# Ordering of the ScalarE sum-of-squares passes that share one scratch area in the RMS-norm statistics

A Trainium2 kernel in raw Bass, reviewed for correctness before it was run.

## The reference

~~~python
import jax, jax.numpy as jnp
from jax import lax
import numpy as np
D_MODEL = 1024
BATCH = 1
SEQ = 256
DEPTH = 2
CHUNK = 64
PLE_DIM = 256
EPS = 1e-6
NEG_INF = -1e30
RET_HEADS = 4
RET_QK_DIM = 64
RET_V_DIM = 128
RET_ROPE_THETA = 10000.0
CA_HEADS = 8
CA_HEAD_DIM = 64
CA_BACK_CHUNKS = 8
CA_MAX_REL = 128
SW_Q_HEADS = 16
SW_KV_HEADS = 2
SW_HEAD_DIM = 64
SW_WINDOW = 128
SW_BACK_CHUNKS = SW_WINDOW // CHUNK - 1
ROPE_THETA = 500000.0
ROPE_DIM = SW_HEAD_DIM // 4
MOE_GROUPS = 4
MOE_EXPERTS_PER_GROUP = 4
MOE_TOP_K = 2
MOE_D_FF = 512
N_EVEN = (DEPTH + 1) // 2
N_ODD = DEPTH // 2
EVEN_IN_WIDTH = 2 * RET_HEADS * RET_QK_DIM + 2 * RET_HEADS * RET_V_DIM + 3 * CA_HEADS * CA_HEAD_DIM
EVEN_MIX_WIDTH = RET_HEADS * RET_V_DIM + CA_HEADS * CA_HEAD_DIM
ODD_IN_WIDTH = (SW_Q_HEADS + 2 * SW_KV_HEADS) * SW_HEAD_DIM
ODD_MIX_WIDTH = SW_Q_HEADS * SW_HEAD_DIM
kernel_name = "hybrid_streaming_retention_chunkattn_swa_hmoe"
def rms_norm(x, w):
    xf = x.astype(jnp.float32)
    y = xf * lax.rsqrt(jnp.mean(xf * xf, axis=-1, keepdims=True) + EPS)
    return (y * w.astype(jnp.float32)).astype(x.dtype)
def rope(x, pos, rot_dim, theta):
    half = rot_dim // 2
    inv = theta ** (-jnp.arange(half, dtype=jnp.float32) / half)
    ang = pos.astype(jnp.float32)[:, None] * inv[None, :]
    cos = jnp.cos(ang)[None, :, None, :]
    sin = jnp.sin(ang)[None, :, None, :]
    xr = x[..., :rot_dim].astype(jnp.float32)
    x1, x2 = xr[..., :half], xr[..., half:]
    rot = jnp.concatenate([x1 * cos - x2 * sin, x2 * cos + x1 * sin], axis=-1).astype(x.dtype)
    return jnp.concatenate([rot, x[..., rot_dim:]], axis=-1)
def chunk_band(t, n_back):
    b, s = t.shape[:2]
    nc = s // CHUNK
    rest = t.shape[2:]
    tc = t.reshape((b, nc, CHUNK) + rest)
    pad = jnp.zeros((b, n_back, CHUNK) + rest, t.dtype)
    tp = jnp.concatenate([pad, tc], axis=1)
    idx = jnp.arange(nc)[:, None] + jnp.arange(n_back + 1)[None, :]
    band = tp[:, idx]
    return band.reshape((b, nc, (n_back + 1) * CHUNK) + rest)
def band_mask(nc, n_back):
    valid = (jnp.arange(nc)[:, None] + jnp.arange(n_back + 1)[None, :]) >= n_back
    return jnp.repeat(valid, CHUNK, axis=1)
def retention_chunkwise(q, k, v):
    b, s, h, dk = q.shape
    dv = v.shape[-1]
    nc = s // CHUNK
    log_g = jnp.log(1.0 - 2.0 ** (-5.0 - jnp.arange(h, dtype=jnp.float32)))
    idx = jnp.arange(CHUNK, dtype=jnp.float32)
    intra_decay = jnp.exp(log_g[:, None, None] * jnp.abs(idx[:, None] - idx[None, :]))
    q_decay = jnp.exp(log_g[None, :] * (idx[:, None] + 1.0))
    k_decay = jnp.exp(log_g[:, None] * (CHUNK - 1.0 - idx[None, :]))
    chunk_decay = jnp.exp(log_g * CHUNK)
    qc = q.astype(jnp.float32).reshape(b, nc, CHUNK, h, dk)
    kc = k.astype(jnp.float32).reshape(b, nc, CHUNK, h, dk) * (dk ** -0.5)
    vc = v.astype(jnp.float32).reshape(b, nc, CHUNK, h, dv)
    scores = jnp.einsum('bnihd,bnjhd->bnhij', qc, kc) * intra_decay[None, None]
    inner = jnp.einsum('bnhij,bnjhe->bnihe', scores, vc)
    kv = jnp.einsum('bnjhd,bnjhe,hj->bnhde', kc, vc, k_decay)
    def step(state, kv_n):
        return chunk_decay[None, :, None, None] * state + kv_n, state
    init = jnp.zeros((b, h, dk, dv), jnp.float32)
    _, states = lax.scan(step, init, jnp.moveaxis(kv, 1, 0))
    states = jnp.moveaxis(states, 0, 1)
    cross = jnp.einsum('bnihd,bnhde->bnihe', qc, states) * q_decay[None, None, :, :, None]
    return (inner + cross).reshape(b, s, h, dv)
def chunk_relbias_attention(q, k, v, rel_bias):
    b, s, h, d = q.shape
    nc = s // CHUNK
    band = (CA_BACK_CHUNKS + 1) * CHUNK
    qc = q.reshape(b, nc, CHUNK, h, d)
    kb = chunk_band(k, CA_BACK_CHUNKS)
    vb = chunk_band(v, CA_BACK_CHUNKS)
    sc = jnp.einsum('bnihd,bnjhd->bnhij', qc, kb).astype(jnp.float32) * (d ** -0.5)
    dist = jnp.arange(CHUNK)[:, None] + CA_BACK_CHUNKS * CHUNK - jnp.arange(band)[None, :]
    bucket = jnp.clip(dist, -CA_MAX_REL, CA_MAX_REL) + CA_MAX_REL
    bias = rel_bias[:, bucket].astype(jnp.float32)
    sc = sc + bias[None, None]
    mask = band_mask(nc, CA_BACK_CHUNKS)
    sc = jnp.where(mask[None, :, None, None, :], sc, NEG_INF)
    pr = jax.nn.softmax(sc, axis=-1).astype(v.dtype)
    o = jnp.einsum('bnhij,bnjhd->bnihd', pr, vb)
    return o.reshape(b, s, h * d)
def sliding_window_sink_attention(q, k, v, sinks):
    b, s, hq, d = q.shape
    hkv = k.shape[2]
    g = hq // hkv
    nc = s // CHUNK
    qc = q.reshape(b, nc, CHUNK, hkv, g, d)
    kb = chunk_band(k, SW_BACK_CHUNKS)
    vb = chunk_band(v, SW_BACK_CHUNKS)
    sc = jnp.einsum('bnikgd,bnjkd->bnkgij', qc, kb).astype(jnp.float32) * (d ** -0.5)
    mask = band_mask(nc, SW_BACK_CHUNKS)
    sc = jnp.where(mask[None, :, None, None, None, :], sc, NEG_INF)
    sink_col = jnp.broadcast_to(sinks.astype(jnp.float32).reshape(hkv, g)[None, None, :, :, None, None],
                                sc.shape[:-1] + (1,))
    pr = jax.nn.softmax(jnp.concatenate([sc, sink_col], axis=-1), axis=-1)[..., :-1].astype(v.dtype)
    o = jnp.einsum('bnkgij,bnjkd->bnikgd', pr, vb)
    return o.reshape(b, s, hq * d)
def even_mixer(h, pos, w_in, ret_gn, rel_bias, w_out):
    b, s, _ = h.shape
    proj = h @ w_in
    widths = [RET_HEADS * RET_QK_DIM, RET_HEADS * RET_QK_DIM, RET_HEADS * RET_V_DIM,
              RET_HEADS * RET_V_DIM, CA_HEADS * CA_HEAD_DIM, CA_HEADS * CA_HEAD_DIM,
              CA_HEADS * CA_HEAD_DIM]
    splits = [int(c) for c in np.cumsum(widths)[:-1]]
    rq, rk, rv, rg, aq, ak, av = jnp.split(proj, splits, axis=-1)
    rq = rope(rq.reshape(b, s, RET_HEADS, RET_QK_DIM), pos, RET_QK_DIM, RET_ROPE_THETA)
    rk = rope(rk.reshape(b, s, RET_HEADS, RET_QK_DIM), pos, RET_QK_DIM, RET_ROPE_THETA)
    rv = rv.reshape(b, s, RET_HEADS, RET_V_DIM)
    ro = retention_chunkwise(rq, rk, rv)
    mu = jnp.mean(ro, axis=-1, keepdims=True)
    var = jnp.mean(jnp.square(ro - mu), axis=-1, keepdims=True)
    ro = ((ro - mu) * lax.rsqrt(var + EPS)).reshape(b, s, RET_HEADS * RET_V_DIM)
    ro = ro * ret_gn.astype(jnp.float32)
    ret_out = (jax.nn.silu(rg.astype(jnp.float32)) * ro).astype(h.dtype)
    aq = aq.reshape(b, s, CA_HEADS, CA_HEAD_DIM)
    ak = ak.reshape(b, s, CA_HEADS, CA_HEAD_DIM)
    av = av.reshape(b, s, CA_HEADS, CA_HEAD_DIM)
    att_out = chunk_relbias_attention(aq, ak, av, rel_bias)
    return jnp.concatenate([ret_out, att_out], axis=-1) @ w_out
def odd_mixer(h, pos, w_qkv, b_qkv, sinks, w_out, b_out):
    b, s, _ = h.shape
    proj = h @ w_qkv + b_qkv
    qw = SW_Q_HEADS * SW_HEAD_DIM
    kw = SW_KV_HEADS * SW_HEAD_DIM
    q, k, v = jnp.split(proj, [qw, qw + kw], axis=-1)
    q = rope(q.reshape(b, s, SW_Q_HEADS, SW_HEAD_DIM), pos, ROPE_DIM, ROPE_THETA)
    k = rope(k.reshape(b, s, SW_KV_HEADS, SW_HEAD_DIM), pos, ROPE_DIM, ROPE_THETA)
    v = v.reshape(b, s, SW_KV_HEADS, SW_HEAD_DIM)
    o = sliding_window_sink_attention(q, k, v, sinks)
    return o @ w_out + b_out
def hierarchical_moe(h, w_group, b_group, w_router, b_router, w_gate, w_up, w_down):
    b, s, d = h.shape
    t = h.reshape(b * s, d)
    g_logits = (t @ w_group).astype(jnp.float32) + b_group.astype(jnp.float32)
    g_prob = jax.nn.softmax(g_logits, axis=-1)
    g_idx = jnp.argmax(g_logits, axis=-1)
    g_w = jnp.max(g_prob, axis=-1)
    g_onehot = jax.nn.one_hot(g_idx, MOE_GROUPS, dtype=jnp.float32)
    e_logits = jnp.einsum('td,dge->tge', t, w_router).astype(jnp.float32) + b_router.astype(jnp.float32)
    e_sel = jnp.einsum('tge,tg->te', e_logits, g_onehot)
    top_v, top_i = lax.top_k(e_sel, MOE_TOP_K)
    top_w = jax.nn.softmax(top_v, axis=-1)
    e_gate = jnp.sum(jax.nn.one_hot(top_i, MOE_EXPERTS_PER_GROUP, dtype=jnp.float32) * top_w[..., None], axis=1)
    gates = g_onehot[:, :, None] * (g_w[:, None] * e_gate)[:, None, :]
    out = jnp.zeros_like(t)
    for gi in range(MOE_GROUPS):
        hg = jnp.einsum('td,edf->tef', t, w_gate[gi])
        hu = jnp.einsum('td,edf->tef', t, w_up[gi])
        act = jax.nn.silu(hg) * hu * gates[:, gi, :, None].astype(t.dtype)
        out = out + jnp.einsum('tef,efd->td', act, w_down[gi])
    return out.reshape(b, s, d)
def setup_inputs(seed: int = 0) -> dict:
    key = jax.random.key(seed)
    ks = jax.random.split(key, 24)
    def nrm(k, shape, fan_in):
        return jax.random.normal(k, shape, jnp.float32) * (fan_in ** -0.5)
    def gain(k, shape):
        return 1.0 + 0.05 * jax.random.normal(k, shape, jnp.float32)
    G, E, F = MOE_GROUPS, MOE_EXPERTS_PER_GROUP, MOE_D_FF
    return {
        "x": jax.random.normal(ks[0], (BATCH, SEQ, D_MODEL), jnp.float32),
        "p": jax.random.normal(ks[1], (DEPTH, BATCH, SEQ, PLE_DIM), jnp.float32),
        "norm_mix": gain(ks[2], (DEPTH, D_MODEL)),
        "norm_ffn": gain(ks[3], (DEPTH, D_MODEL)),
        "norm_ple": gain(ks[4], (DEPTH, D_MODEL)),
        "final_norm": gain(ks[5], (D_MODEL,)),
        "even_w_in": nrm(ks[6], (N_EVEN, D_MODEL, EVEN_IN_WIDTH), D_MODEL),
        "even_ret_gn": gain(ks[7], (N_EVEN, RET_HEADS * RET_V_DIM)),
        "even_rel_bias": 0.2 * jax.random.normal(ks[8], (N_EVEN, CA_HEADS, 2 * CA_MAX_REL + 1), jnp.float32),
        "even_w_out": nrm(ks[9], (N_EVEN, EVEN_MIX_WIDTH, D_MODEL), EVEN_MIX_WIDTH),
        "odd_w_qkv": nrm(ks[10], (N_ODD, D_MODEL, ODD_IN_WIDTH), D_MODEL),
        "odd_b_qkv": 0.02 * jax.random.normal(ks[11], (N_ODD, ODD_IN_WIDTH), jnp.float32),
        "odd_sinks": 0.5 * jax.random.normal(ks[12], (N_ODD, SW_Q_HEADS), jnp.float32),
        "odd_w_out": nrm(ks[13], (N_ODD, ODD_MIX_WIDTH, D_MODEL), ODD_MIX_WIDTH),
        "odd_b_out": 0.02 * jax.random.normal(ks[14], (N_ODD, D_MODEL), jnp.float32),
        "moe_w_group": nrm(ks[15], (DEPTH, D_MODEL, G), D_MODEL),
        "moe_b_group": 0.01 * jax.random.normal(ks[16], (DEPTH, G), jnp.float32),
        "moe_w_router": nrm(ks[17], (DEPTH, D_MODEL, G, E), D_MODEL),
        "moe_b_router": 0.01 * jax.random.normal(ks[18], (DEPTH, G, E), jnp.float32),
        "moe_w_gate": nrm(ks[19], (DEPTH, G, E, D_MODEL, F), D_MODEL),
        "moe_w_up": nrm(ks[20], (DEPTH, G, E, D_MODEL, F), D_MODEL),
        "moe_w_down": nrm(ks[21], (DEPTH, G, E, F, D_MODEL), F),
        "ple_w_proj": nrm(ks[22], (DEPTH, PLE_DIM, D_MODEL), PLE_DIM),
        "ple_w_gate": nrm(ks[23], (DEPTH, D_MODEL, D_MODEL), D_MODEL),
    }
def reference(x, p, norm_mix, norm_ffn, norm_ple, final_norm,
              even_w_in, even_ret_gn, even_rel_bias, even_w_out,
              odd_w_qkv, odd_b_qkv, odd_sinks, odd_w_out, odd_b_out,
              moe_w_group, moe_b_group, moe_w_router, moe_b_router,
              moe_w_gate, moe_w_up, moe_w_down, ple_w_proj, ple_w_gate):
    pos = jnp.arange(x.shape[1])
    h = x
    for i in range(DEPTH):
        hn = rms_norm(h, norm_mix[i])
        if i % 2 == 0:
            j = i // 2
            mix = even_mixer(hn, pos, even_w_in[j], even_ret_gn[j], even_rel_bias[j], even_w_out[j])
        else:
            j = i // 2
            mix = odd_mixer(hn, pos, odd_w_qkv[j], odd_b_qkv[j], odd_sinks[j], odd_w_out[j], odd_b_out[j])
        h = h + mix
        h = h + hierarchical_moe(rms_norm(h, norm_ffn[i]), moe_w_group[i], moe_b_group[i],
                                 moe_w_router[i], moe_b_router[i],
                                 moe_w_gate[i], moe_w_up[i], moe_w_down[i])
        gate = jax.nn.sigmoid(rms_norm(h, norm_ple[i]) @ ple_w_gate[i])
        h = h + gate * (p[i] @ ple_w_proj[i])
    return rms_norm(h, final_norm)
_drawn_inputs = setup_inputs
def setup_inputs(seed=0):
    import zlib
    import numpy as np
    out = dict(_drawn_inputs(seed))
    spreads = {}
    factors = {'norm_ple': 3.366,
     'odd_b_qkv': 2.683,
     'odd_sinks': 8.0,
     'moe_b_group': 4.276,
     'moe_b_router': 7.79}
    for name, (base, spread) in spreads.items():
        noise = np.random.default_rng([zlib.crc32(name.encode()), seed]).standard_normal(out[name].shape)
        drawn = base * np.exp(spread * noise) if base else spread * noise
        out[name] = __import__('jax').numpy.asarray(drawn.astype(out[name].dtype))
    for name, factor in factors.items():
        out[name] = (out[name] * factor).astype(out[name].dtype)
    return out
~~~

## The kernel before

This version failed with a data race:

~~~text
RaceCondition: Single-core race (core 0)
WRITE(normalised) without proper synchronization with prior op WRITE(normalised) which is Activation instruction #2, but this WRITE is only synchronized with Activation instructions through #0.
Prior Instruction I-2905 : ACT Activation wait:S[x0_landed]>=16 out=[dt.float32@normalised_set+1024:[[4096, 128], [1, 1024]], dt.float32@norm_stats_set:[[42, 128], [1, 1]]] in=[dt.float32@residual_set:[[2048, 128], [1, 1024]], 0, 1, 0] func=ActivationFunctionType.Square  update:S[squares_ready]++1
Current Instruction I-2907 : ACT Activation wait:S[x1_landed]>=16 out=[dt.float32@normalised_set+1024:[[4096, 128], [1, 1024]], dt.float32@norm_stats_set+1:[[42, 128], [1, 1]]] in=[dt.float32@residual_set+1024:[[2048, 128], [1, 1024]], 0, 1, 0] func=ActivationFunctionType.Square  update:S[squares_ready]++1
~~~

Parts that the change does not touch are left out, as marked.

~~~python
from contextlib import ExitStack
import numpy as np
import concourse.bass as bass
from concourse import mybir
F32 = mybir.dt.float32
F32R = mybir.dt.float32r
I32 = mybir.dt.int32
ALU = mybir.AluOpType
ACT = mybir.ActivationFunctionType
AX = mybir.AxisListType
P = 128
D = 1024
KD = D // P
SEQ = 256
TT = SEQ // P
EPS = 1e-6
NEG = -1e30
CHUNK = 64
RH, RV = 4, 128
CH = 8
HD = 64
SH, SKV = 16, 2
ROT = 16
MAXREL = 128
REL_W = 3 * P - 1
G, E = 4, 4
NE = G * E
FF = 512
KF = FF // P
PD = 256
BLK = 64
SLOTS = 2 * SEQ
LAST = SLOTS - BLK
MAXOV = 8
NSLOT = 9
UN = 4096
# ... lines 37 to 41 left out
SCRATCH = (15, 16, 17)
DMAS = {**{n: 1 for n in range(120)}, **{n: 0 for n in (6, 7, 8, 11, 67, 68)}, U_HALVES0: 2, U_OUT1: 2, U_OUT1 + 1: 2}
C_ID, C_LOW, C_ONE, C_M0, C_M1 = 0, 128, 256, 384, 512
C_COSR, C_SINR, C_COSO, C_SINO, C_REV, C_PM = 704, 832, 960, 992, 1024, 1028
C_N = 1029
# ... lines 47 to 84 left out
OV_STEPS = {"products": ["gate_up", "turned", "y", "scattered"],
# ... lines 86 to 90 left out
def build(nc, x, p, norm_mix, norm_ffn, norm_ple, final_norm, even_w_in, even_ret_gn, even_rel_bias, even_w_out,
# ... lines 92 to 96 left out
    with ExitStack() as ctx:
        def sb(name, shape, dt=F32):
            return ctx.enter_context(nc.sbuf_tensor(name, shape, dt))
        named = {}
        def sem(name):
            if name not in named:
                named[name] = ctx.enter_context(nc.semaphore(name))
            return named[name]
        W = sb("weights", [P, NSLOT, UN])
        H = sb("residual", [P, TT, D])
        XB = sb("normalised", [P, 2 * TT * D])
        C = sb("constants", [P, C_N])
        NW = sb("norm_weights", [P, 6, KD])
        GN = sb("ret_gn", [P, 4])
        WR = sb("router_weights", [P, 2, KD, 20])
        BR = sb("router_bias", [P, 2, 20])
        SK = sb("sinks", [P, SH])
        ST = sb("norm_stats", [P, 7, 6])
        NSK = sb("minus_sinks", [P, SH])[:, :]
        HALF = sb("minus_half", [P, 8])
        RT = sb("router_temps", [P, 480])
        TBL = sb("block_table", [1, 17 + 2 * MAXOV], I32)
        with nc.sbuf_tensor("arena", [P, 7936], F32) as AR:
            pass
        with nc.sbuf_tensor("rows_split", [P, 2, TT, D], F32R) as HL:
            pass
        XE = sb("expert_rows", [P, 2, KD, BLK])
        YS = sb("expert_outputs", [P, 2, FF])
        GRIDS = sb("block_grids", [P, 4, 128])
        XO = sb("overflow_rows", [P, KD, BLK])[:, :, :]
        sb("rows_split_rest", [P, 1024])
        PHT = sb("gather_onehots", [P, TT, SLOTS], F32R)
        SROW = sb("token_slots", [P, 2, SEQ])[:, :, :]
        WROW = sb("token_gates", [P, 2, SEQ])[:, :, :]
        PT2 = sb("scatter_onehots", [P, 2, SEQ])
        PTMP = sb("first_onehots", [P, SEQ])[:, :]
        ACTT = sb("hidden_turned", [P, KF, BLK])[:, :, :]
        TH, AG, US = (sb(name, [P, 256])[:, :] for name in ("gate_tanh", "gate_silu", "hidden"))
        SM = RT[:, 80:144].rearrange("p (n h) -> p n h", n=4)
        ES = RT[:, 144:176].rearrange("p (t h) -> p t h", t=TT)
        B = [ctx.enter_context(nc.psum_tensor(f"bank{n}", [P, 512], F32)) for n in range(8)]
        XT = XB[:, TT * D:2 * TT * D].rearrange("p (k s) -> p k s", k=KD)
# ... lines 139 to 141 left out
        SCR = W[:, 6:8, :].rearrange("p n u -> p (n u)")
        AQT = ar(0, 1024).rearrange("p (c s) -> p c s", c=4)
        AKT = ar(1024, 2048).rearrange("p (c s) -> p c s", c=4)
        AV = ar(2048, 3072).rearrange("p (t n) -> p t n", t=TT)
        RT4 = ar(3072, 4096).rearrange("p (c s) -> p c s", c=4)
        RVV = ar(4096, 5120).rearrange("p (t n) -> p t n", t=TT)
        GATE = ar(5120, 6144).rearrange("p (t n) -> p t n", t=TT)
        MIXA = ar(6144, 7168).rearrange("p (t n) -> p t n", t=TT)
        RET = W[:, 8, 0:1024].rearrange("p (t n) -> p t n", t=TT)
        RP0 = ar(0, 1024).rearrange("p (h s) -> p h s", h=RH)
        RP1 = ar(1024, 1536).rearrange("p (h s) -> p h s", h=RH)
        STG = [XB[:, n * 1024:(n + 1) * 1024].rearrange("p (t n) -> p t n", t=TT) for n in range(2)]
        REL = AR[0:CH, 7168:7168 + 768]
        TOEP = ar(0, 2048)
        FLIP = ar(2048, 2048 + P)
        BIAS = SCR[:, 0:2048].rearrange("p (h s) -> p h s", h=CH)
        DEC = SCR[:, 2048:3072].rearrange("p (h s) -> p h s", h=RH)
        SC0 = [SCR[:, 3072 + 512 * n:3584 + 512 * n] for n in range(2)]
        PT0 = [SCR[:, 4096 + 512 * n:4608 + 512 * n] for n in range(2)]
        RRO = SCR[:, 5120:6144].rearrange("p (t n) -> p t n", t=TT)
        RTB = SCR[:, 6144:7168].rearrange("p (t n) -> p t n", t=TT)
        THR = SCR[:, 7168:8192].rearrange("p (t n) -> p t n", t=TT)
        BNS = RT[:, 0:48].rearrange("p (t h n) -> p t h n", t=TT, h=RH)
        BNA = RT[:, 48:64].rearrange("p (t h n) -> p t h n", t=TT, h=RH)
        BNE = RT[:, 64:72]
        BNR = RT[:, 72:80]
# ... lines 168 to 170 left out
        KV = ar(2048, 2560).rearrange("p (t n) -> p t n", t=TT)
        KDUP = ar(2560, 3072).rearrange("p (t g r n) -> p t g r n", t=TT, g=SKV, r=2)
        RB1 = ar(3072, 3648).rearrange("p (t h n) -> p t h n", t=TT, h=SH + SKV)
        VM = ar(3648, 3776)
        BQ = ar(3840, 5120)
        BO = ar(3840, 4864)
# ... lines 177 to 180 left out
        JUNK = XB[:, 1024:2048]
        XS = XB[:, 0:KD * SLOTS].rearrange("p (k s) -> p k s", k=KD)
        IOTA = XB[:, 2048:2048 + SLOTS]
        TMP = XB[:, 2560:3584].rearrange("p (t s) -> p t s", t=TT)
        PH = PHT[:, :, :]
        HSP = [HL[:, part] for part in range(2)]
        GRID = [GRIDS[:, n, :] for n in range(4)]
        PINT = ar(3072, 3584).rearrange("p (k s) -> p k s", k=2)
        PIN = ar(3584, 4096).rearrange("p (t n) -> p t n", t=TT)
        THG = ar(0, 2048).rearrange("p (t n) -> p t n", t=TT)
        FW = ar(4096, 5120)
        OUTB = ar(5120, 7168).rearrange("p (t n) -> p t n", t=TT)
# ... lines 193 to 305 left out
        def _(pool):
# ... lines 307 to 354 left out
            for t in range(TT):
                pool.wait_ge(sem("hT_ready"), 2 * (2 * 3 + t) + 2)
                pool.wait_ge(sem("squares_ready"), 2 * 3 + t + 1)
                pool.tensor_tensor(H[:, t, :], H[:, t, :], BO, ALU.add).then_inc(sem("bo_added"), 1)
            power(4)
# ... lines 360 to 363 left out
        def _(pe):
# ... lines 365 to 515 left out
            def experts(l, u0):
# ... lines 517 to 532 left out
                M = RT[:, 100:132].rearrange("p (t e) -> p t e", t=TT)
# ... lines 534 to 570 left out
                    for f in range(KF):
                        for half in range(2):
                            mm = pe.matmul(B[7][half * BLK:(half + 1) * BLK, :], ACTT[:, 2 * (f % 2) + f // 2, :],
                                           wd[:, f, half * 512:(half + 1) * 512], start=(f == 0), stop=(f == KF - 1))
                    return mm
                def scatter(par, start, t, stop=False):
                    for half in range(2):
                        r = slice(half * BLK, (half + 1) * BLK)
                        mm = pe.matmul(B[2 * t + half][:, :], PT2[r, par, tok(t)], YS[r, par, :], start=start, stop=stop)
                    return mm
                def wait_unit(n):
                    s, w = landed(n)
                    pe.wait_ge(s, w)
                def step(e):
                    def v(after=0):
                        return NE * l + e + after
                    if e < NE:
                        pe.wait_ge(sem("xe_ready"), v(1))
                        if v() >= 2:
                            pe.wait_ge(sem("act_ready"), v(-1))
                        n = u0 + 3 * e
                        wait_unit(n)
                        wait_unit(n + 1)
                        gate_up(B[4 + e % 2], XE[:, e % 2], n % NSLOT).then_inc(sem("gate_up_ready"), 1)
                    if e >= 1:
                        pe.wait_ge(sem("act_ready"), v())
                        if v() >= 2:
                            pe.wait_ge(sem("actt_ready"), v(-1))
                        turned_back().then_inc(sem("act_turned"), 1)
                    if e in (3, 5):
                        k = (e - 3) // 2
                        pe.wait_ge(sem("p_landed"), 16 * (l + 1))
                        if k:
                            pe.wait_ge(sem("pT_copied"), 2 * l + 1)
                        for t in range(TT):
                            mm = pe.transpose(B[6][:, SEQ + t * P:SEQ + (t + 1) * P], PIN[:, t, k * P:(k + 1) * P], ident)
                        mm.then_inc(sem("pT_ready"), 1)
                    if e >= 2:
                        pe.wait_ge(sem("pt2_ready"), v(-1))
                        pe.wait_ge(sem("ys_ready"), v(-1))
                        scatter(e % 2, e == 2, 0)
                        scatter(e % 2, e == 2, 1).then_inc(sem("sc_done"), 1)
                    if e >= 1:
                        wait_unit(u0 + 3 * (e - 1) + 2)
                        pe.wait_ge(sem("actt_ready"), v())
                        if v() >= 2:
                            pe.wait_ge(sem("ys_ready"), v(-1))
                        down(unit(u0 + 3 * (e - 1) + 2).rearrange("p (k d) -> p k d", k=KF)).then_inc(sem("y_ready"), 1)
                for e in range(NE + 1):
                    step(e)
                pe.wait_ge(sem("table_ready"), 2 * l + 2)
                novf = pe.value_load(TBL[0:1, 16:17], min_val=0, max_val=MAXOV - 1)
                with pe.If(novf > 0):
                    pe.drain().then_inc(ov_sem(l, "used"), 1)
                    with pe.Fori(0, novf) as b:
                        pe.wait_ge(ov_sem(l, "landed"), b * 48 + 48)
                        ov_wait(pe, l, b, "rows")
                        gate_up(B[4], XO, 0).then_inc(ov_sem(l, "products"), 1)
                        ov_wait(pe, l, b, "act")
                        pe.matmul(B[7][:, :], PT2[:, 1, 0:P], YS[:, 1, :], start=True, stop=True)
                        turned_back().then_inc(ov_sem(l, "products"), 1)
                        ov_wait(pe, l, b, "hidden")
                        down(W[:, 2, :].rearrange("p (k d) -> p k d", k=KF)).then_inc(ov_sem(l, "products"), 1)
                        ov_wait(pe, l, b, "y_out")
                        ov_wait(pe, l, b, "onehots")
                        scatter(0, False, 0)
                        scatter(0, False, 1).then_inc(ov_sem(l, "products"), 1)
                        pe.drain().then_inc(ov_sem(l, "used"), 1)
                pe.wait_ge(sem("pt2_ready"), NE * (l + 1))
                pe.wait_ge(sem("ys_ready"), NE * (l + 1))
                for t in range(TT):
                    scatter(1, False, t, stop=True).then_inc(sem("moe_ready"), 1)
            def ple(l, gate, halves):
                kn = 3 * l + 2
                def p_product(t):
                    pe.wait_ge(sem("h_updates"), h_done(kn - 1, t))
                    pe.wait_ge(sem("pT_copied"), 2 * l + 2)
                    s, v = landed(halves)
                    pe.wait_ge(s, v)
                    wp = unit(halves)[:, 0:2 * D].rearrange("p (k n) -> p k n", k=2)
                    for half in range(2):
                        for k in range(2):
                            mm = pe.matmul(B[2 * t + half][:, :], PINT[:, k, tok(t)], wp[:, k, half * 512:(half + 1) * 512],
                                           start=(k == 0), stop=(k == 1))
                    mm.then_inc(sem("pp_ready"), 1)
                transposes(kn, 0, (4, 5))
                p_product(0)
                transposes(kn, 1, (6, 7))
                xt_ready(kn, 0)
                project_rows(gate, 0, 4, "pg_ready")
                project_rows(gate + 1, 0, 5, "pg_ready")
                p_product(1)
                xt_ready(kn, 1)
                project_rows(gate, 1, 6, "pg_ready")
                if l == 0:
                    transposes(3, 0, (0, 1))
                project_rows(gate + 1, 1, 7, "pg_ready")
            experts(0, U_MOE0)
            ple(0, U_GATE0, U_HALVES0)
            def turn_q(t, banks):
                pe.wait_ge(sem("q1_rotated"), t + 1)
                for half in range(2):
                    for c in range(4):
                        mm = pe.transpose(B[banks[half]][:, tok(c)], Q1[:, t, (4 * half + c) * P:(4 * half + c + 1) * P], ident)
                    mm.then_inc(sem("q1_turned"), 1)
            def turn_k(t, bank):
                pe.wait_ge(sem("q1_rotated"), t + 1)
                for g in range(SKV):
                    mm = pe.transpose(B[bank][:, tok(g)], KDUP[:, t, g].rearrange("p r n -> p (r n)"), ident)
                mm.then_inc(sem("k1_turned"), 1)
            def scores1(n):
                t, g, heads = odd_group(n)
                pe.wait_ge(sem("k1T_copied"), t + 1)
                pe.wait_ge(sem("q1T_by_dve"), t + 1)
                pe.wait_ge(sem("q1T_by_act"), t + 1)
                if n >= 2:
                    pe.wait_ge(sem("s1_exp"), 4 * (n - 1))
                for i, h in enumerate(heads):
                    r = slice(64 * (h % 2), 64 * (h % 2) + 64)
                    if t == 0:
                        mm = pe.matmul(B[4 + n % 2][:, tok(i)], Q1T[r, h // 2, 0:P], K1T[r, g, 0:P], start=True, stop=True)
                    else:
                        pe.matmul(B[4 + n % 2][0:64, tok(i)], Q1T[r, h // 2, P:P + 64], K1M[r, g, :], start=True, stop=True)
                        mm = pe.matmul(B[4 + n % 2][64:P, tok(i)], Q1T[r, h // 2, P + 64:SEQ], K1T[r, g, P:SEQ],
                                       start=True, stop=True)
                mm.then_inc(sem("s1_ready"), 1)
            def probs1(n):
                pe.wait_ge(sem("p1_scaled"), n + 1)
                if n >= 2:
                    pe.wait_ge(sem("pt1_copied"), n - 1)
                for i in range(4):
                    mm = pe.transpose(B[2 + n % 2][:, tok(i)], SC1[n % 2][:, tok(i)], ident)
                mm.then_inc(sem("pt1_ready"), 1)
            def values1(n):
                t, g, heads = odd_group(n)
                pe.wait_ge(sem("pt1_copied"), n + 1)
                half, cols = slice(64 * g, 64 * g + 64), slice(P + 64 * g, P + 64 * g + 64)
                if t == 0:
                    pe.wait_ge(sem("qkv_added"), 6)
                    mm = pe.matmul(B[heads[0] % 2][half, :], KV[:, 0, cols], PT1[n % 2], start=True, stop=True)
                else:
                    pe.wait_ge(sem("values_mixed"), 2)
                    dst, prob = quad(B[6 + heads[0] % 2])[half], PT1[n % 2].rearrange("p (h q) -> p h q", h=4)
                    pe.matmul(dst[:, :, 0:64], VM[:, 64 * g:64 * g + 64], prob[:, :, 0:64], start=True, stop=True)
                    mm = pe.matmul(dst[:, :, 64:P], KV[:, 1, cols], prob[:, :, 64:P], start=True, stop=True)
                mm.then_inc(sem("pv1_ready"), 1)
            def mixed(t):
                pe.wait_ge(sem("mix1T_by_dve"), t + 1)
                pe.wait_ge(sem("mix1T_by_act"), t + 1)
            xt_ready(3, 0)
            project_rows(U_QKV, 0, 4, "qkv_ready")
            transposes(3, 1, (2, 3))
            project_rows(U_QKV + 1, 0, 5, "qkv_ready")
            project_rows(U_HALVES0, 0, 0, "qkv_ready", width=256, first=2 * D)
            xt_ready(3, 1)
            project_rows(U_QKV, 1, 6, "qkv_ready")
            turn_q(0, (2, 3))
            turn_k(0, 0)
            project_rows(U_QKV + 1, 1, 7, "qkv_ready")
            scores1(0)
            scores1(1)
            project_rows(U_HALVES0, 1, 1, "qkv_ready", width=256, first=2 * D)
            probs1(0)
            scores1(2)
            probs1(1)
            values1(0)
            scores1(3)
            turn_q(1, (6, 7))
            probs1(2)
            values1(1)
            pe.wait_ge(sem("q1T_by_dve"), 2)
            turn_k(1, 6)
            probs1(3)
            values1(2)
            scores1(4)
            scores1(5)
            values1(3)
            mixed(0)
            project_rows(U_OUT1, 0, 0, "out1_ready")
            probs1(4)
            scores1(6)
            probs1(5)
            values1(4)
            scores1(7)
            project_rows(U_OUT1 + 1, 0, 1, "out1_ready")
            probs1(6)
            values1(5)
            probs1(7)
            values1(6)
            values1(7)
            mixed(1)
            experts(1, U_MOE1)
            ple(1, U_GATE1, U_HALVES1)
        @block.scalar
        def _(act):
            def squares(kn, t):
                if kn == 0:
                    act.wait_ge(sem(f"x{t}_landed"), 16)
                else:
                    act.wait_ge(sem("h_updates"), h_done(kn - 1, t))
                act.activation(JUNK, H[:, t, :], ACT.Square, accum_out=ST[:, kn, t:t + 1]).then_inc(sem("squares_ready"), 1)
            def xt_evac(kn, t, bank):
                act.wait_ge(sem("hT_ready"), 2 * (2 * kn + t) + 2)
                for kk in range(4):
                    i = act.activation(XT[:, 4 + kk, tok(t)], B[bank][:, tok(kk)], ACT.Copy, scale=NW[:, kn, 4 + kk:5 + kk])
                i.then_inc(sem("xT_by_act"), 1)
            def copy(dst, src):
                return act.activation(dst, src, ACT.Copy)
            act.dma_start(REL[:, 0:257], even_rel_bias[0]).then_inc(sem("rel_landed"), 16)
            squares(0, 0)
            squares(0, 1)
            act.wait_ge(sem("rel_reversed"), 2)
            act.dma_start(rel_rows, REL[:, 384:384 + REL_W]).then_inc(sem("rel_stored"), 16)
            act.wait_ge(sem("rel_stored"), 16)
            act.dma_start(FLIP, flip).then_inc(sem("bias_landed"), 16)
            act.dma_start(TOEP.rearrange("p (h s) -> p h s", h=CH), toeplitz(rel_rows)).then_inc(sem("bias_landed"), 16)
            act.dma_start(DEC.rearrange("p h s -> p (h s)"), decay).then_inc(sem("decay_landed"), 16)
            act.wait_ge(sem("first_norm_landed"), 16)
            xt_evac(0, 0, 5)
            xt_evac(0, 1, 7)
            dst = {0: STG[0], 1: STG[1], 2: AV, 3: STG[0], 4: RVV}
            def in_evac(u):
                act.wait_ge(sem("rstd_ready"), 2)
                act.wait_ge(sem("in_ready"), 2 * u + 2)
                if u == 3:
                    act.wait_ge(sem("aqk_turned"), 2)
                act.activation(dst[u][:, 1, :], B[2 * (u % 2) + 1][:, :], ACT.Copy, scale=rstd(0, 1)).then_inc(sem("in_by_act"), 1)
            def even_heads(g):
                return (4, 128) if g < 2 else (2, 256)
            def exps0(g):
                nh, keys = even_heads(g)
                act.wait_ge(sem("max0_ready"), g + 1)
                for i in range(nh):
                    h = head0(g, i)
                    t = 0 if g < 2 else 1
                    s = SC0[g % 2][:, i * keys:(i + 1) * keys]
                    act.activation(s, s, ACT.Exp, bias=SM[:, t, h:h + 1], accum_out=SM[:, 2 + t, h:h + 1])\
                        .then_inc(sem("s0_exp"), 1)
            def pt_evac0(g):
                act.wait_ge(sem("pt0_ready"), g + 1)
                if g >= 2:
                    act.wait_ge(sem("pv0_ready"), g - 1)
                copy(PT0[g % 2][:, :], B[6][:, :]).then_inc(sem("pt0_copied"), 1)
            in_evac(0)
            in_evac(1)
            act.wait_ge(sem("aqk_turned"), 2)
            copy(AQT[:, 2:4, :].rearrange("p c s -> p (c s)"), B[5][:, :]).then_inc(sem("aqkT_by_act"), 1)
            act.wait_ge(sem("aqk_turned"), 4)
            copy(AKT[:, 2:4, :].rearrange("p c s -> p (c s)"), B[7][:, :]).then_inc(sem("aqkT_by_act"), 1)
            in_evac(2)
            exps0(0)
            exps0(1)
            in_evac(3)
            pt_evac0(0)
            pt_evac0(1)
            exps0(2)
            exps0(3)
            in_evac(4)
            pt_evac0(2)
            pt_evac0(3)
            exps0(4)
            exps0(5)
            for t in range(TT):
                act.wait_ge(sem("in_ready"), 10 + t + 1)
                act.wait_ge(sem("rstd_halved"), 1)
                act.activation(THR[:, t, :], B[2 + t][:, :], ACT.Tanh, scale=HR0[:, t:t + 1]).then_inc(sem("rg_tanh"), 1)
            pt_evac0(4)
            pt_evac0(5)
            act.wait_ge(sem("rqk_turned"), 2)
            copy(RT4[:, 2:4, :].rearrange("p c s -> p (c s)"), B[5][:, :]).then_inc(sem("rqkT_by_act"), 1)
            act.wait_ge(sem("mix0_turned"), 2)
            copy(XT[:, 6:8, :].rearrange("p c s -> p (c s)"), B[7][:, :]).then_inc(sem("mix0T_by_act"), 1)
            act.wait_ge(sem("mix0_turned"), 4)
            act.wait_ge(sem("gn_halved"), 1)
            for c in range(2):
                i = act.activation(XT[:, 2 + c, :], B[5][:, c * SEQ:(c + 1) * SEQ], ACT.Copy, scale=GN[:, 2 + c:3 + c])
            i.then_inc(sem("mix0T_by_act"), 1)
            def experts(l, u0):
                kn = 3 * l + 1
                for t in range(TT):
                    squares(kn, t)
                    xt_evac(kn, t, 5 + 2 * t)
                act.wait_ge(sem(f"out{l}_ready"), 4)
                for t in range(TT):
                    act.wait_ge(sem("rstd_ready"), 2 * kn + t + 1)
                    act.activation(HSP[0][:, t, :], H[:, t, :], ACT.Copy, scale=rstd(kn, t)).then_inc(sem("hs_high"), 1)
                act.wait_ge(sem("g_below_max"), l + 1)
                act.activation(RT[:, 20:28], RT[:, 20:28], ACT.Exp).then_inc(sem("g_exp"), 1)
                act.wait_ge(sem("second_below_first"), l + 1)
                act.activation(RT[:, 84:86], RT[:, 84:86], ACT.Exp).then_inc(sem("second_exp"), 1)
                act.wait_ge(sem("srow_ready"), l + 1)
                copy(SROW.rearrange("p c s -> p (c s)"), B[2][:, :])
                act.activation(WROW.rearrange("p c s -> p (c s)"), B[3][:, :], ACT.Copy, scale=0.5).then_inc(sem("srow_copied"), 1)
                def rows(e):
                    off = act.value_load(TBL[0:1, e:e + 1], min_val=0, max_val=LAST)
                    if NE * l + e >= 2:
                        act.wait_ge(sem("gate_up_ready"), NE * l + e - 1)
                    copy(XE[:, e % 2], XS[:, :, bass.ds(off, BLK)]).then_inc(sem("xe_ready"), 1)
                for k in (4, 5, 0, 1):
                    act.wait_ge(sem("rows_ready"), 8 * l + (k - 3 if k > 3 else 8))
                    act.activation(XS[:, k, :], B[k][:, :], ACT.Copy, scale=NW[:, kn, k:k + 1]).then_inc(sem("rows_by_act"), 1)
                act.wait_ge(sem("rows_by_act"), 4 * (l + 1))
                act.wait_ge(sem("rows_by_dve"), 4 * (l + 1))
                act.wait_ge(sem("table_ready"), 2 * l + 1)
                rows(0)
                rows(1)
                def step(e):
                    v = NE * l + e
                    if e < NE:
                        act.wait_ge(sem("gate_up_ready"), v + 1)
                        if v >= 1:
                            act.wait_ge(sem("ag_ready"), v)
                        act.activation(TH, B[4 + e % 2][:, 0:256], ACT.Tanh, scale=0.5).then_inc(sem("th_ready"), 1)
                    if e < NE - 2:
                        rows(e + 2)
                    if 1 <= e <= NE:
                        act.wait_ge(sem("y_ready"), v)
                        if e >= 3:
                            act.wait_ge(sem("sc_done"), (NE - 1) * l + e - 2)
                        copy(YS[:, (e - 1) % 2, :], B[7][:, :]).then_inc(sem("ys_ready"), 1)
                for e in range(NE + 1):
                    step(e)
                act.wait_ge(sem("table_ready"), 2 * l + 2)
                novf = act.value_load(TBL[0:1, 16:17], min_val=0, max_val=MAXOV - 1)
                with act.If(novf > 0):
                    act.wait_ge(sem("sc_done"), (NE - 1) * (l + 1))
                    with act.Fori(0, novf) as b:
                        off = act.value_load(TBL[0:1, bass.ds(b + 17, 1)], min_val=0, max_val=LAST)
                        act.wait_ge(ov_sem(l, "used"), b + 1)
                        copy(XO, XS[:, :, bass.ds(off, BLK)]).then_inc(ov_sem(l, "copies"), 1)
                        ov_wait(act, l, b, "gate_up")
                        act.activation(TH, B[4][:, 0:256], ACT.Tanh, scale=0.5).then_inc(ov_sem(l, "copies"), 1)
                        ov_wait(act, l, b, "y")
                        copy(YS[:, 0, :], B[7][:, :]).then_inc(ov_sem(l, "copies"), 1)
            def turned_rows(l, t):
                kn = 3 * l + 2
                xt_evac(kn, t, 5 + 2 * t)
                squares(kn, t)
            def gate_tanh(l, t, half):
                act.wait_ge(sem("rstd_ready"), 2 * (3 * l + 2) + t + 1)
                act.wait_ge(sem("pg_ready"), 4 * l + 2 * t + half + 1)
                act.activation(THG[:, t, half * 512:(half + 1) * 512], B[4 + 2 * t + half][:, :], ACT.Tanh,
                               scale=rstd(3 * l + 2, t)).then_inc(sem("pg_tanh"), 1)
            experts(0, U_MOE0)
            turned_rows(0, 0)
            turned_rows(0, 1)
            gate_tanh(0, 0, 0)
            gate_tanh(0, 0, 1)
            squares(3, 0)
            gate_tanh(0, 1, 0)
            xt_evac(3, 0, 1)
            gate_tanh(0, 1, 1)
            squares(3, 1)
            xt_evac(3, 1, 3)
            def q_evac(t, bank):
                act.wait_ge(sem("q1_turned"), 2 * t + 2)
                copy(Q1T[:, 4:8, tok(t)], quad(B[bank])).then_inc(sem("q1T_by_act"), 1)
            def exps1(n):
                t, g, heads = odd_group(n)
                act.wait_ge(sem("max1_ready"), n + 1)
                if n >= 2:
                    act.wait_ge(sem("pt1_ready"), n - 1)
                for i, h in enumerate(heads):
                    act.activation(SC1[n % 2][:, tok(i)], B[4 + n % 2][:, tok(i)], ACT.Exp, bias=SM[:, t, h:h + 1],
                                   scale=HD ** -0.5, accum_out=SM[:, 2 + t, h:h + 1]).then_inc(sem("s1_exp"), 1)
                act.wait_ge(sem("sink_below_max"), n + 1)
                hs = slice(heads[0], heads[3] + 1, 2)
                act.activation(ES[:, t, hs], ES[:, t, hs], ACT.Exp).then_inc(sem("sink_exp"), 1)
            def pt_evac1(n):
                act.wait_ge(sem("pt1_ready"), n + 1)
                if n >= 2:
                    act.wait_ge(sem("pv1_ready"), n - 1)
                copy(PT1[n % 2], B[2 + n % 2][:, :]).then_inc(sem("pt1_copied"), 1)
            def mix_evac(t):
                act.wait_ge(sem("pv1_ready"), 4 * t + 4)
                copy(XT[:, 1:KD:2, tok(t)], quad(B[1 + 6 * t])).then_inc(sem("mix1T_by_act"), 1)
            q_evac(0, 3)
            exps1(0)
            exps1(1)
            pt_evac1(0)
            exps1(2)
            pt_evac1(1)
            exps1(3)
            q_evac(1, 7)
            pt_evac1(2)
            pt_evac1(3)
            exps1(4)
            mix_evac(0)
            exps1(5)
            pt_evac1(4)
            exps1(6)
            pt_evac1(5)
            exps1(7)
            pt_evac1(6)
            pt_evac1(7)
            mix_evac(1)
            experts(1, U_MOE1)
            turned_rows(1, 0)
            turned_rows(1, 1)
            gate_tanh(1, 0, 0)
            gate_tanh(1, 0, 1)
# ... lines 972 to 976 left out
        def _(dve):
# ... lines 978 to 982 left out
            def mean_square(kn, t):
                times = 4.0 if kn in (2, 5) else 1.0
                dve.wait_ge(sem("squares_ready"), 2 * kn + t + 1)
                dve.tensor_scalar(ST[:, kn, 2 + t:3 + t], ST[:, kn, t:t + 1], times / D, times * EPS, ALU.mult, ALU.add)\
                    .then_inc(sem("ms_ready"), 1)
# ... lines 988 to 1117 left out
            def experts(l, u0):
# ... lines 1119 to 1130 left out
                LGE = t3(140, 20)
                LG, LE = LGE[:, :, 0:4], LGE[:, :, 4:20]
                GB, GE, GX, GS, GOH = t3(20, 4), t3(28, 4), t3(36, 1), t3(38, 1), t3(40, 4)
# ... lines 1134 to 1136 left out
                M = t3(100, NE)
                O1, O2, EL, SLT = t3(180, NE), t3(212, NE), t3(244, NE), t3(276, NE)
                CNT, NBK, CI, NI, OFF = (RT[:, 308 + 16 * n:324 + 16 * n] for n in range(5))
                S1, S2 = t3(404, 1), t3(406, 1)
                OC, OFW = RT[:, 408:424], RT[:, 424:440]
# ... lines 1142 to 1431 left out
_INS = ["x", "p", "norm_mix", "norm_ffn", "norm_ple", "final_norm", "even_w_in", "even_ret_gn", "even_rel_bias",
        "even_w_out", "odd_w_qkv", "odd_b_qkv", "odd_sinks", "odd_w_out", "odd_b_out", "moe_w_group", "moe_b_group",
        "moe_w_router", "moe_b_router", "moe_w_gate", "moe_w_up", "moe_w_down", "ple_w_proj", "ple_w_gate"]
def kernel(**inputs):
# ... lines 1436 to 1441 left out
    for name, a in [(n, inputs[n]) for n in _INS] + [("const", const), ("decay", decay), ("flip", flip)]:
        a = np.ascontiguousarray(a)
        arrays[f"in_{name}_dram"] = a
        args.append(nc.dram_tensor(f"in_{name}_dram", a.shape, mybir.dt.from_np(a.dtype), kind="ExternalInput").ap())
    args.append(nc.dram_tensor("out_0_dram", (1, SEQ, D), F32, kind="ExternalOutput").ap())
    args.append(nc.dram_tensor("rel_rows_dram", (CH, REL_W), F32, kind="Internal").ap())
# ... lines 1448 to 1451 left out
~~~

## The change

Each RMS norm takes its sum of squares with a ScalarE Square activation. The accumulator output goes to `ST`, and the elementwise result is thrown away into the shared scratch `JUNK`. The change makes every such pass after the first wait on `squares_ready` until all earlier passes have completed, so that two discarded outputs are never in flight over the same bytes. No extra SBUF is needed, and the existing counter is reused with its existing numbering.

~~~diff
--- before.py
+++ after.py
@@ -767,8 +767,10 @@
                 if kn == 0:
                     act.wait_ge(sem(f"x{t}_landed"), 16)
                 else:
                     act.wait_ge(sem("h_updates"), h_done(kn - 1, t))
+                if 2 * kn + t > 0:
+                    act.wait_ge(sem("squares_ready"), 2 * kn + t)
                 act.activation(JUNK, H[:, t, :], ACT.Square, accum_out=ST[:, kn, t:t + 1]).then_inc(sem("squares_ready"), 1)
             def xt_evac(kn, t, bank):
                 act.wait_ge(sem("hT_ready"), 2 * (2 * kn + t) + 2)
                 for kk in range(4):
~~~

## The check

The check is the build for the chip, then a run in the instruction-level simulator with its race detector on. The run must end, and the outputs must be finite and agree with the reference within bounds. The ways it can end:

A. it passes
B. a data race: two accesses to the same memory (SBUF, PSUM or DRAM) that nothing orders, a PSUM bank conflict among them
C. a semaphore race: a wait that different increments can meet, or an increment or clear that is not ordered with a wait and can change what the wait sees
D. deadlock or hang: instructions wait on each other for ever, whether the build finds the cycle, the simulator stops, or the run times out
E. NaN or inf turns up in an output or on the way
F. wrong values: finite, but they differ from the reference by more than the check allows
G. a read of memory that was never written or still holds another tile's data, or an access out of bounds
H. the build refuses the kernel: no space, an operand or instruction that the hardware rules do not allow, or a check of the builder such as low-precision accumulation
I. the chip stops the program with an error

## The review, before the run

**Reported race.** `JUNK = XB[:, 1024:2048]` is one buffer for every pass. `squares(0, 0)` and `squares(0, 1)` ran back to back, separated only by `x0_landed` and `x1_landed`. The second now also waits for `squares_ready` >= 1, which the first raises on completion. The file already has ScalarE wait on its own counter elsewhere, in `act.wait_ge(sem("rows_by_act"), 4 * (l + 1))`.

**Counts.**
- The visible calls run (0,0), (0,1), (1,0), (1,1), (2,0), (2,1), (3,0), (3,1), (4,0), (4,1), (5,0), (5,1).
- Before call (kn, t), exactly 2·kn + t increments have been issued, all by ScalarE.
- `squares(3, 0)` waits for 6 and `squares(3, 1)` for 7, even with `gate_tanh` and `xt_evac` in between.
- The tail calls for kn = 6 are not shown. `ST` has seven rows, so they should need 12 and 13, and they fit if they run in t order.
- Every increment waited for is earlier in the same in-order queue, so the new wait cannot form a cycle.
- VectorE (`2 * kn + t + 1`) and Pool (`2 * 3 + t + 1`) wait on unchanged values. No second incrementing engine is visible.

**Later pairs.** `h_updates` for tile 1 says nothing about the square of tile 0 in pairs such as (2,0)/(2,1), so these had the same hole. The wait sits inside `squares`, so it covers all of them.

**`JUNK` against other users of XB[1024:2048].**
- `STG[1]` takes columns 1024 to 2047. `in_evac(1)` writes 1536 to 2047 after `rstd_ready` >= 2, which follows both squares through `mean_square`. PE's reads of `STG[1]` precede the output projection, and `squares(1, t)` waits for the `h_updates` that follow it.
- `XS` slices 2 and 3 occupy the same bytes. They can be filled only after `rows_ready`, hence after `hs_high`, `rstd_ready` and both squares of that norm.
- `rows(e)` reads a `BLK`-wide window of every slice of `XS`. `squares(2, 0)` and `squares(5, 0)` wait for an H update that follows `moe_ready`, and PE reaches that after every `xe_ready`. The overflow reads pass through `ov_wait(pe, l, b, "rows")` before PE ends the layer.
- `squares(4, 0)` may start after tile 0's update only, but ScalarE has already passed `mix_evac(1)`, which needs `pv1_ready` >= 8. PE's remaining odd-projection operand is `XT`, at columns 2048 and up, disjoint from `JUNK`.

**H reads.** Pool's in-place `BO` add waits for the matching square explicitly. The other H updates should depend on the rstd built from that square: `rstd(0, t)` in the evacuations, `hs_high` in the experts, `gate_tanh` in the gate.

**`ST`.** Each pass writes its own column `ST[:, kn, t:t + 1]`, and VectorE reads it after the count.

**Build and numerics.** Two or three waits before one activation already occur in `in_evac` and `pt_evac0`. No shape, dtype, allocation or arithmetic changes. The arena pieces add up: `XE` through `rows_split_rest` total 4096 columns, the size of `rows_split`, and `PHT` through `hidden` bring it to 7936.

**MoE counters, spot check.** Scatter steps e = 2..16 give 15 `sc_done` increments per layer, matching `(NE - 1) * (l + 1)`. The `ys_ready` and `xe_ready` numbering is consistent.

**Least trust.** The earlier run stopped on one of ScalarE's first activations, so it says nothing about the rest of the program. The aliases between `arena`, `rows_split` and the expert buffers, and the left-out VectorE and Pool code writing `IOTA`, `TMP` and the odd-layer buffers, are where another unordered pair could sit. Nothing visible shows one.

Chances: A 0.63, B 0.22, C 0.02, D 0.03, E 0.01, F 0.05, G 0.02, H 0.01, I 0.01.

Forecast: A

## The result

The version failed with a data race.

~~~text
PsumBankConflict: PSUM bank conflict (core 0): DVE READ(bank6) and the earlier PE WRITE(bank6) both use PSUM bank 6, partitions 0-31, and nothing orders them: the earlier instruction is PE instruction #441 and engine DVE is only synchronized with PE instructions through #439. Two engines may not access one 2048-byte PSUM bank within the same 32-partition quadrant at the same time, reads included and whether or not their bytes overlap (here partitions 0-127 on PE and 0-127 on DVE): the bank is one single-ported RAM per partition and the hardware does not arbitrate. On trn2 the NEFF runs to completion and NRT reports TRAINIUM_NC_ERROR_TYPE_PSUM_COLLISION (NRT_EXEC_COMPLETED_WITH_ERR, code 1004), a colliding read can return corrupted data and a colliding Activation or DVE write is mostly dropped; measured for every pairing of a PE write, an Activation read or write and a DVE read or write in one block, clean across quadrants and across banks. Order the two with a semaphore wait, or put them on different banks. (neuron-cc's scheduler fences such pairs, in a pass concourse does not run; Tile serializes the accesses to each PSUM bank.)
Prior Instruction I-1014 :  PE Matmult out=[dt.float32@bank6_set+384:[[512, 128], [1, 128]]] in=[dt.float32@constants_set:[[1029, 128], [1, 128]], dt.float32@arena_set+3840:[[7936, 128], [1, 128]]] start_tensor_calc=True stop_tensor_calc=True is_transpose=True tile_size=(128, 128) tile_position=(0, 0)  update:S[pT_ready]++1
Current Instruction I-4334 : DVE TensorCopy wait:S[y_ready]>=2 out=[dt.float32@hidden_turned_set:[[256, 128], [1, 256]]] in=[dt.float32@bank6_set:[[512, 128], [1, 256]]]  update:S[actt_ready]++1
~~~

## The repair

A later version passed the same check. Against the failing version:

~~~diff
--- before.py
+++ after.py
@@ -590,38 +590,38 @@
                             pe.wait_ge(sem("act_ready"), v(-1))
                         n = u0 + 3 * e
                         wait_unit(n)
                         wait_unit(n + 1)
                         gate_up(B[4 + e % 2], XE[:, e % 2], n % NSLOT).then_inc(sem("gate_up_ready"), 1)
                     if e >= 1:
                         pe.wait_ge(sem("act_ready"), v())
                         if v() >= 2:
                             pe.wait_ge(sem("actt_ready"), v(-1))
+                        if e in (4, 6):
+                            pe.wait_ge(sem("pT_copied"), 2 * l + e // 2 - 1)
                         turned_back().then_inc(sem("act_turned"), 1)
-                    if e in (3, 5):
-                        k = (e - 3) // 2
-                        pe.wait_ge(sem("p_landed"), 16 * (l + 1))
-                        if k:
-                            pe.wait_ge(sem("pT_copied"), 2 * l + 1)
-                        for t in range(TT):
-                            mm = pe.transpose(B[6][:, SEQ + t * P:SEQ + (t + 1) * P], PIN[:, t, k * P:(k + 1) * P], ident)
-                        mm.then_inc(sem("pT_ready"), 1)
                     if e >= 2:
                         pe.wait_ge(sem("pt2_ready"), v(-1))
                         pe.wait_ge(sem("ys_ready"), v(-1))
                         scatter(e % 2, e == 2, 0)
                         scatter(e % 2, e == 2, 1).then_inc(sem("sc_done"), 1)
                     if e >= 1:
                         wait_unit(u0 + 3 * (e - 1) + 2)
                         pe.wait_ge(sem("actt_ready"), v())
                         if v() >= 2:
                             pe.wait_ge(sem("ys_ready"), v(-1))
                         down(unit(u0 + 3 * (e - 1) + 2).rearrange("p (k d) -> p k d", k=KF)).then_inc(sem("y_ready"), 1)
+                    if e in (3, 5):
+                        k = (e - 3) // 2
+                        pe.wait_ge(sem("p_landed"), 16 * (l + 1))
+                        for t in range(TT):
+                            mm = pe.transpose(B[6][:, SEQ + t * P:SEQ + (t + 1) * P], PIN[:, t, k * P:(k + 1) * P], ident)
+                        mm.then_inc(sem("pT_ready"), 1)
                 for e in range(NE + 1):
                     step(e)
                 pe.wait_ge(sem("table_ready"), 2 * l + 2)
                 novf = pe.value_load(TBL[0:1, 16:17], min_val=0, max_val=MAXOV - 1)
                 with pe.If(novf > 0):
                     pe.drain().then_inc(ov_sem(l, "used"), 1)
                     with pe.Fori(0, novf) as b:
                         pe.wait_ge(ov_sem(l, "landed"), b * 48 + 48)
                         ov_wait(pe, l, b, "rows")
~~~

## Which parts matter

Each of these was run through the same check:

- only the part of the repair at lines 599 to 607 (from `turned_back().then_inc(sem("act_turned"), 1)`) of the failing version: deadlocked ("DeadlockException: Deadlock detected! / simulate(): machine quiescent with 10 timeline(s) still parked — deadlock: /   core 0 I-1052: parked on DeviceAcquire { device: Engine { engine: PE, component: WAIT_STAGE }, role: OTHER, parts: DeviceParts { mask: 65535, mode: 0 } }")
- only the part of the repair at lines 619 to 619 (from `for e in range(NE + 1):`) of the failing version: failed with a data race, as before

## Why

**The fault.** It lies in the MoE `step(e)` on the PE, in lines that the change did not touch. The order in the failing version is:

1. `turned_back().then_inc(sem("act_turned"), 1)`.
2. For `e in (3, 5)`, two transposes into `B[6][:, SEQ + t * P:SEQ + (t + 1) * P]`, the last of which raises `pT_ready`.
3. The scatter.
4. `pe.wait_ge(sem("actt_ready"), v())`, followed by `down`.

The tool shows VectorE copying columns 0 to 255 of bank 6 into `hidden_turned` and raising `actt_ready`. The transposes write columns 256 to 511 of the same bank. The only waits between `turned_back` and them are `p_landed` and, for k = 1, `pT_copied`. Neither covers VectorE's read of the other half. The wait that does, on `actt_ready`, comes after them.

**Tying the message to a trip.** The PE write reads `arena+3840`. `PIN` starts at 3584 with 256 columns per t, so this is t = 1, k = 0, hence e = 3. Its output is `bank6_set+384`, which is SEQ + P.

The VectorE wait `y_ready>=2` belongs to layer 0, because a layer has 16 `y_ready` increments. It is satisfied by the `down` of step 2, which precedes step 3's `turned_back`, so it adds no ordering. The message says VectorE is synchronised with the PE through #439 and that the write is #441. This fits #439 as the last instruction of `turned_back` and #440 and #441 as the two transposes. The body of `turned_back` and the VectorE code are left out above, so that mapping is inferred. The columns are disjoint, but the rule is per bank and quadrant.

**The change under review.** The earlier pair of writes to `normalised` is not reported again, and the run got further. The bank 6 conflict has nothing to do with `squares`.

**The repair.** It moves the transposes behind `down`. At step 3 of layer 0 the PE has then passed `actt_ready` >= 3, so VectorE's read is over before the PE writes bank 6 again. This is a real ordering and does not merely silence the check.

The repair also adds `pT_copied` waits before `turned_back` at steps 4 and 6, for `2 * l + 1` and `2 * l + 2`. They keep the next `turned_back` out of the bank until the transposed input has been copied out. The dropped `if k:` wait is made redundant by the one at step 4.

**Runs of parts.** The first part alone deletes the old block and adds the waits, so the printed PE code no longer raises `pT_ready`. In code order the PE waits for `pT_copied` at step 4. The copier, whose code is left out, would wait for a `pT_ready` that nothing before that point raises. This is a missing producer, which accounts for the deadlock. The parked instruction I-1052 cannot be placed from the evidence.

The second part alone adds the block behind `down` but leaves the old one in place, and it raced as before. Neither part passes alone.

**Not settled.** The move without the `pT_copied` waits was not run. Whether VectorE's own order already protected that side lies in left-out lines. Step 5 has the same shape as step 3, but the run stopped before reaching it.

## On a chip

It can do harm on a chip. The Trainium skill's page "PSUM — Partial Sum Buffer" says that a TensorE write and a VectorE read of one bank and quadrant at the same time raise `PSUM_COLLISION` with status 1004, disjoint columns included, and that colliding readers mostly get wrong data. Whether the two would overlap in a given run depends on timing that nothing here shows.

## The review in hindsight

The review's account of the `squares_ready` wait held, and it rightly said that the earlier run proved nothing about the rest. The "**MoE counters, spot check.**" was right in what it counted, `sc_done`, `ys_ready` and `xe_ready`, but it went no further. The step that went wrong is "**Least trust.**", which named SBUF buffers only and concluded "Nothing visible shows one". No map of PSUM banks was made.

The printed code allows one. In `experts`, `scatter` uses banks 0 to 3, `gate_up` uses `B[4 + e % 2]` and `down` uses bank 7. That points to bank 6 for `turned_back`, even though its body is left out. The input transposes start at column `SEQ` of `B[6]`, which hints that the lower 256 columns are in use, and `ACTT` is 4 × 64 = 256 wide.

The transposes stand after the `act_turned` increment and before `pe.wait_ge(sem("actt_ready"), v())`. So the copy that `act_turned` should release can still be open when the PE writes the bank again. The review gave B 0.22.

## What to carry to other kernels

When a fix clears the first race in a hand-synchronised kernel, the rest of the program is still unproved, so audit it as well. For every PSUM bank, list each writer and reader in queue order. Check that a matmul or transpose into one half of a bank waits for the other engine's read of the other half, because disjoint columns give no protection. When a block moves, check both sides: the read before it, and the next writer of the bank after it.
